# A change to a kernel

A Trainium2 kernel in raw Bass. Each change is traced through the code before it is run; then its result is given, and at the end why.

## The inputs

From the reference program:

~~~python
D_MODEL = 1024
BATCH = 1
SEQ = 256
DEPTH = 1
ATT_Q_HEADS = 8
ATT_KV_HEADS = 2
ATT_HEAD_DIM = 64
WINDOW = 128
ATT_BLOCK = 128
GLA_HEADS = 4
GLA_DK = 64
GLA_DV = 128
GLA_GATE_RANK = 16
GLA_GATE_NORMALIZER = 16.0
GLA_CHUNK = 64
N_EXPERTS = 32
TOP_K = 4
D_EXPERT = 1024
SWIGLU_LIMIT = 7.0
SWIGLU_ALPHA = 1.702
MOE_BLOCK = 128
NORM_EPS = 1e-6
ATT_WIDTH = ATT_Q_HEADS * ATT_HEAD_DIM
ATT_KV_WIDTH = ATT_KV_HEADS * ATT_HEAD_DIM
GLA_K_WIDTH = GLA_HEADS * GLA_DK
GLA_V_WIDTH = GLA_HEADS * GLA_DV
MIX_WIDTH = ATT_WIDTH + GLA_V_WIDTH
IN_SPLITS = (ATT_WIDTH, ATT_KV_WIDTH, ATT_KV_WIDTH, GLA_K_WIDTH, GLA_K_WIDTH, GLA_V_WIDTH, GLA_V_WIDTH, GLA_GATE_RANK)
IN_WIDTH = 2 * ATT_WIDTH + 2 * ATT_KV_WIDTH + 2 * GLA_K_WIDTH + 2 * GLA_V_WIDTH + GLA_GATE_RANK - ATT_WIDTH
D_FF = 2816
A_HEADS = 8
A_HEAD_DIM = 64
A_WIDTH = A_HEADS * A_HEAD_DIM
MOBA_BLOCK = 256
MOBA_TOPK = 3
Q_CHUNK = 64
G_GROUPS = 8
G_CHUNK = 128
G_WIDTH = 512
G_GROUP_DIM = G_WIDTH // G_GROUPS
def setup_inputs(seed=0):
    out = dict(first_inputs(seed))
    for name, value in second_inputs(seed + 1).items():
        if name != "x":
            out[name + "_2"] = value
    return out
def setup_inputs(seed=0):
    import zlib
    import numpy as np
    out = dict(_drawn_inputs(seed))
    spreads = {}
    factors = {'g_post_mix': 4.626,
     'g_post_ffn': 8.0,
     'g_gla_norm': 2.715,
     'sinks': 4.359,
     'b_router': 3.606,
     'b_mlp1': 7.807,
     'b_mlp2': 8.0,
     'ffn1_norm_2': 2.792,
     'mix_norm_2': 2.812,
     'gmlp_ln_g_2': 8.0,
     'gmlp_ln_b_2': 45.82,
     'gmlp_b_s_2': 3.798,
     'b_gate_2': 8.0,
     'ffn2_norm_2': 3.149}
    for name, (base, spread) in spreads.items():
        noise = np.random.default_rng([zlib.crc32(name.encode()), seed]).standard_normal(out[name].shape)
        drawn = base * np.exp(spread * noise) if base else spread * noise
        out[name] = __import__('jax').numpy.asarray(drawn.astype(out[name].dtype))
    for name, factor in factors.items():
        out[name] = (out[name] * factor).astype(out[name].dtype)
    return out
~~~

## The kernel

This version passes the check below. Parts that the changes do not touch are left out, as marked.

~~~python
from contextlib import ExitStack
import concourse.bass as bass
from concourse import mybir
F32 = mybir.dt.float32
F32R = mybir.dt.float32r
U32 = mybir.dt.uint32
I32 = mybir.dt.int32
ALU = mybir.AluOpType
ACT = mybir.ActivationFunctionType
AX = mybir.AxisListType
P = 128
S = 256
D = 1024
TT = S // P
KC = D // P
HALF = 512
EPS = 1e-6
NEG = -1e30
QH, KVH, HD = 8, 2, 64
# ... lines 20 to 22 left out
E, TOPK = 32, 4
CAP = 64
# ... lines 25 to 32 left out
RAW1, PAIRS1 = 5, 3
RAW, PAIRS = 4, 3
# ... lines 35 to 37 left out
C_MOE = N_MIX1
# ... lines 39 to 42 left out
def build(nc, a, out):
    ctx = ExitStack()
    with ctx:
        sb = lambda name, shape, dt=F32: ctx.enter_context(nc.sbuf_tensor(name, shape, dt))
        sem = lambda name: ctx.enter_context(nc.semaphore(name))
        PS = ctx.enter_context(nc.psum_tensor("PS", [P, 8, HALF], F32))
        X = sb("X", [P, TT, D])
        H = sb("H", [P, TT, D])
# ... lines 51 to 57 left out
        gains = sb("gains", [P, 4, D])
        ss = sb("ss", [P, TT])
        ident = sb("ident", [P, P])
# ... lines 61 to 64 left out
        before = sb("before", [P, P])
        ones = sb("ones", [P, P])
# ... lines 67 to 75 left out
            scr = experts.enter_context(nc.sbuf_tensor("scr", [P, 9440], F32))
            HT = experts.enter_context(nc.sbuf_tensor("HT", [P, KC, S], F32))
# ... lines 78 to 84 stand in the diff
        ring2 = sb("ring2", [P, RAW, 2048])
        w_hi, w_lo = sb("w_hi", [P, PAIRS, 2048], F32R), sb("w_lo", [P, PAIRS, 2048], F32R)
# ... lines 87 to 92 left out
        def cut(*shape, at, parts=P, of=None):
            n = 1
            for x in shape:
                n *= x
            v = (scr if of is None else of)[0:parts, at:at + n]
            if len(shape) == 1:
                return v
# ... lines 100 to 105 stand in the diff
        kT2 = cut(2, S, at=1024)
        va = cut(TT, P, at=1536)
# ... lines 108 to 113 left out
        apart = (cut(HALF, at=3848), cut(HALF, at=3848), cut(HALF, at=2816))
# ... lines 115 to 166 left out
        ssum = cut(8, at=384)
        G = cut(TT, E, at=392)
# ... lines 169 to 182 stand in the diff
        xsT = cut(4, 2, CAP, at=5296)
        selgT = cut(TT, P, at=5808)
        xg = cut(HALF, at=6064)[0:CAP, :]
        xl = cut(HALF, at=6576)[0:CAP, :]
        sg = cut(HALF, at=7088)[0:CAP, :]
        aa = cut(2, HALF, at=7600)[0:CAP]
        aT = cut(2, 4, CAP, at=8624)
        ys = gains[:, 0, 0:HALF]
# ... lines 191 to 196 left out
        weights_used = sem("weights_used")
# ... lines 198 to 200 left out
        load_gains2 = sem("load_gains2")
        load_bada2, load_gains1, load_gains3 = sem("load_bada2"), sem("load_gains1"), sem("load_gains3")
        load_moe, load_mix2, load_wr = sem("load_moe"), sem("load_mix2"), sem("load_wr")
# ... lines 204 to 208 left out
        ones_set, rows_ps, v_ready = sem("ones_set"), sem("rows_ps"), sem("v_ready")
        ada_sb = sem("ada_sb")
        ada_ps = sem("ada_ps")
        ada_ev = sem("ada_ev")
        mix_done, mix_w = sem("mix_done"), sem("mix_w")
        mix_x, mix_h = sem("mix_x"), sem("mix_h")
# ... lines 215 to 230 left out
        gla_pe, gla_dve, gla_act = sem("gla_pe"), sem("gla_dve"), sem("gla_act")
        r_pe, r_dve, r_act = sem("r_pe"), sem("r_dve"), sem("r_act")
# ... lines 233 to 237 left out
        row_ps, row_sg, row_fa, row_turn = sem("row_ps"), sem("row_sg"), sem("row_fa"), sem("row_turn")
# ... lines 239 to 257 left out
                self.sel = sem(tag + "sel")
                self.gather = sem(tag + "gather")
                self.xs = sem(tag + "xs")
                self.xsps = sem(tag + "xsps")
# ... lines 262 to 271 left out
        main, over = Passes("m_"), Passes("o_")
        main.used, main.landed, main.used0 = weights_used, landed, C_MOE
# ... lines 274 to 277 left out
        def raw(n):
            if n < C_MOE:
                return ring1[:, n % RAW1, :]
            return ring2[:, (n - C_FFN1) % RAW, :]
# ... lines 282 to 293 left out
        PROJ = [("gq",), ("ga",), ("gk",), ("gv", 0), ("gv", 1), ("akv",), ("aq", 0), ("aq", 1), ("gg", 0), ("gg", 1)]
        OUT = [("out", 2), ("out", 3), ("out", 0), ("out", 1)]
# ... lines 296 to 302 left out
        SPLIT1 = [LOAD1.index(key) for key in PROJ + OUT]
        used1 = lambda n: USE1.index(LOAD1[n]) + 1
        W_IN = {("gq",): 768, ("gk",): 1024, ("akv",): 512, ("aq", 0): 0, ("aq", 1): 256}
        def chunk_mix1(key):
            if key[0] == "ada":
                _, i, k = key
# ... lines 309 to 335 left out
        def _(sp):
            def load(n, chunk):
                view, src = chunk
                if n >= C_FFN1:
                    sp.wait_ge(lo_ready, n - C_FFN1 + 1)
                elif n >= RAW1:
                    left(n - RAW1)
                sp.dma_start(view(n)[:, :, 0:src.shape[2]], src).then_inc(landing(n)[0], 16)
            def left(n):
                if n in SPLIT1:
                    sp.wait_ge(lo1_ready, SPLIT1.index(n) + 1)
                else:
                    sp.wait_ge(weights_used, used1(n))
# ... lines 349 to 356 left out
            last_of = lambda slot: max(n for n in range(C_MOE) if n % RAW1 == slot)
            for j in range(N_MOE):
# ... lines 359 to 366 stand in the diff
                    sp.wait_ge(weights_used, i * N_MOE + (C_MOE + j + 1))
                    sp.dma_start(*expert_chunk(i + 1, j)).then_inc(landed[j], 16)
            sp.wait_ge(r_dve, R_LIST)
            n_over = sp.value_load(listi[0:1, 32:33], min_val=0, max_val=MAXOVER)
            sp.sem_inc(over_used, SLOTS)
            with sp.If(n_over > 0):
                with sp.Fori(0, n_over) as i:
                    e = sp.value_load(listi[0:1, bass.ds(i, 1)], min_val=0, max_val=E - 1)
                    for j in range(N_MOE):
                        sp.wait_ge(weights_used, C_FFN1 - N_MOE + j + 1)
                        sp.wait_ge(over_used, i * N_MOE + (j + 1))
                        sp.dma_start(*expert_chunk(e, j)).then_inc(over_landed[j], 16)
            def ffn(c0, wg, wu, wd):
                def put(n, dst, src, i):
                    need = n - C_FFN1 + 1
                    sp.wait_ge(lo_ready, need if i is None else i * (3 * FFN_UNROLL) + need)
                    sp.dma_start(dst(n), src).then_inc(landing(n)[0], 16)
# ... lines 384 to 393 left out
                with sp.Fori(0, FFN_LOOPS) as i:
# ... lines 395 to 397 left out
                for b in FFN_TAIL:
# ... lines 399 to 404 stand in the diff
            ffn(C_FFN1, a["ffn1_w_gate_2"][0], a["ffn1_w_up_2"][0], a["ffn1_w_down_2"][0])
# ... lines 406 to 408 left out
            for t in range(TT):
                for hf in range(2):
                    cols = slice(hf * HALF, (hf + 1) * HALF)
                    sp.wait_ge(out_ready, 2 * t + hf + 1)
                    sp.dma_start(out[0, t * P:(t + 1) * P, cols], H[:, t, cols]).then_inc(stored, 16)
            sp.wait_ge(stored, 16 * 2 * TT)
        @block.gpsimd
        def _(pool):
# ... lines 417 to 423 left out
            row = lambda v: v.partition_broadcast(P)
# ... lines 425 to 445 left out
            pool.wait_ge(weights_used, used1(in1("ga")))
            pool.dma_start(gb[:, 0:2], a["b_gla_gate"].rearrange("o (k p) -> p (o k)", p=P),
                           allow_slow_non_contiguous=True).then_inc(load_small, 16)
            pool.dma_start(ggn, row(a["g_gla_norm"][0])).then_inc(load_small, 16)
            pool.dma_start(vec[:, 136:144], row(a["sinks"][0])).then_inc(load_small, 16)
            pool.dma_start(brt, row(a["b_router"][0])).then_inc(load_small, 16)
            pool.dma_start(gup, a["w_gla_gate_up"][0]).then_inc(load_small, 16)
            pool.wait_ge(weights_used, used1(in1("gk")))
            for m in range(2, 6):
                pool.dma_start(mod[:, m, :], row(a["b_ada"][0, m * D:(m + 1) * D])).then_inc(load_bada2, 16)
            for m, g in ((1, "g_post_mix"), (2, "g_pre_ffn"), (3, "g_post_ffn")):
# ... lines 457 to 476 stand in the diff
            for m, g in ((3, "ffn2_norm_2"), (0, "final_norm_2")):
                src = a[g][0] if m == 3 else a[g]
                pool.dma_start(gains[:, m, :], row(src)).then_inc(load_gains3, 16)
# ... lines 480 to 485 left out
        def _(pe):
            def arrived(n):
                pe.wait_ge(*landing(n))
            def ada_part(i, ks, bank):
                for k in ks:
                    n = in1("ada", i, k)
                    arrived(n)
                    for g in range(4):
# ... lines 494 to 507 stand in the diff
                                      H[:, t, (4 * hf + k) * P:(4 * hf + k + 1) * P], ident[:])
# ... lines 509 to 514 left out
                pe.wait_ge(ht_lo, splits_before(stage) + 2 * t + hf + 1)
            def split(n, k, i=None):
# ... lines 517 to 523 stand in the diff
                    pe.wait_ge(lo_ready, need if i is None else i * (3 * FFN_UNROLL) + need)
                    pair = [w[:, at % PAIRS, :] for w in (w_hi, w_lo)]
                return [w.rearrange("p (k n) -> p k n", k=k) for w in pair]
            def stream(n):
                return (HT1_hi, HT1_lo) if n < C_MOE else (HT_hi, HT_lo)
            def product(dst, K, stationary, moving, first=True, last=True):
# ... lines 530 to 540 left out
            def two_cols(n, bank, i=None):
                pair = split(n, 8, i)
                cols_out(n, pair, 0, P, bank, 0)
                cols_out(n, pair, P, P, bank, S).then_inc(weights_used, 1)
            def half_rows(n, j, t, bank):
                half = [v[:, 4 * j:4 * j + 4, t * P:(t + 1) * P] for v in stream(n)]
# ... lines 547 to 551 left out
            def wide_tile(n, j, n_chunks, src, t, b0, ks=range(2)):
                hi, lo = split(n, 2)
# ... lines 554 to 561 left out
            def attention(z, fill):
                q, kk, kb, v, vc = ATTN[z]
                def scores(u):
                    n, par, blks = UNITS[u]
                    W = P * (n + 1)
                    if u >= 2:
                        pe.wait_ge(s_sc[z], u - 1)
                    for i, b in enumerate(blks):
                        mm = pe.matmul(PS[:, SCB + u % 2, i * W:(i + 1) * W],
                                       q[par * HD:(par + 1) * HD, b, n * P:(n + 1) * P],
                                       kk[par * HD:(par + 1) * HD, kb(b), 0:W], start=True, stop=True)
                    mm.then_inc(s_ps[z], 1)
                def turn_probs(u):
                    pe.wait_ge(s_p[z], u + 1)
                    if u >= 2:
                        pe.wait_ge(s_tev[z], u - 1)
                    for i in range(4):
                        mm = pe.transpose(PS[:, TPB + u % 2, i * P:(i + 1) * P],
                                          SCORES[z][:, u % 2, i * P:(i + 1) * P], ident[:])
                    mm.then_inc(s_tps[z], 1)
                def values(u):
                    n, par, blks = UNITS[u]
                    pe.wait_ge(s_tev[z], u + 1)
                    for i, b in enumerate(blks):
                        for kt in range(n + 1):
                            at = (i * (n + 1) + kt) * P
                            mm = pe.matmul(PS[par * HD:(par + 1) * HD, OB + b // 2, (b % 2) * S + n * P:(b % 2) * S + (n + 1) * P],
                                           v[:, kt, vc(b, par):vc(b, par) + HD], PROBT[z][:, u % 2, at:at + P],
                                           start=(kt == 0), stop=(kt == n))
                    mm.then_inc(s_o[z], 1)
                scores(0)
                scores(1)
                for u in range(NU):
                    fill(u)
                    turn_probs(u)
                    if u + 2 < NU:
                        scores(u + 2)
                    values(u)
# ... lines 600 to 615 left out
            hi, lo = split(in1("gq"), 8)
            for k in range(KC):
                pe.wait_ge(ht_lo, k + 1)
                for b, bank in enumerate((0, 3)):
                    cols = slice(b * P, (b + 1) * P)
# ... lines 621 to 626 left out
            pair = split(in1("gk"), 8)
# ... lines 628 to 653 left out
            pair = split(n, 8)
# ... lines 655 to 700 left out
            def turn_gated(pair):
# ... lines 702 to 705 left out
                mm.then_inc(gla_pe, 1)
            def beside(u):
                if u < 2:
# ... lines 709 to 711 left out
                    else:
                        pe.wait_ge(ada_sb, 2)
                else:
# ... lines 715 to 718 left out
                        turn_gated(0)
                    elif u == 5:
# ... lines 721 to 727 stand in the diff
            def out_tile(j, t):
                hi, lo = split(in1("out", j), 2)
                for k in range(2):
                    x_hi, x_lo = [x[:, 2 * j + k, t * P:(t + 1) * P] for x in mix]
                    for x, w in ((x_hi, hi), (x_hi, lo), (x_lo, hi)):
                        for h in range(2):
                            mm = pe.matmul(PS[:, 2 * t + h, :], x, w[:, k, h * HALF:(h + 1) * HALF],
                                           start=(j == 2 and k == 0 and x is x_hi and w is hi),
                                           stop=(j == 1 and k == 1 and x is x_lo))
                return mm
# ... lines 738 to 749 stand in the diff
            def turn_mixed(t):
# ... lines 751 to 767 stand in the diff
            pe.wait_ge(r_sel, 2)
            pe.matmul(PS[:, 5, E:2 * E], before[:], Sel[:, 1, :], start=False, stop=True, skip_group_check=True).then_inc(r_pe, 1)
# ... lines 770 to 784 stand in the diff
                    for h in range(2):
                        mm = pe.matmul(PS[:, 2 * t + h, :], selgT[h * CAP:(h + 1) * CAP, t, :],
                                       ys[h * CAP:(h + 1) * CAP, :], start=False, stop=last, skip_group_check=True)
                return mm
            def gather(s):
                for t in range(TT):
                    for h in range(2):
                        mm = pe.matmul(PS[h * CAP:(h + 1) * CAP, 7, :], sel[:, t, :], H[:, t, h * HALF:(h + 1) * HALF],
                                       start=(t == 0), stop=(t == 1))
                mm.then_inc(s.gather, 1)
            def turn_tokens(s):
                for j in range(2):
                    for k in range(2):
                        q = 2 * j + k
                        mm = pe.transpose(PS[:, 4, q * P:(q + 1) * P], xs[:, 2 * j * P + k:2 * (j + 1) * P:2], ident[:])
                mm.then_inc(s.xsps, 1)
            def expert_pass(s, i, opening=False):
# ... lines 802 to 823 left out
                for j in range(4):
                    w = chunk(j).rearrange("p k (h f c) -> p k h c f", h=2, c=2)
                    for k in range(2):
                        for h in range(2):
                            for c in range(2):
                                mm = pe.matmul(PS[c * CAP:(c + 1) * CAP, 4 + h, :], xsT[:, 2 * (j % 2) + k, j // 2, :],
# ... lines 830 to 832 left out
                    if opening and j == 1:
                        turn_gates()
# ... lines 835 to 848 stand in the diff
                second_matrix(0, range(4)).then_inc(s.used, 1)
                turn_hidden(1, 7)
                turn_tokens(s)
                for t in range(TT):
                    mm = pe.transpose(PS[:, 5, t * P:(t + 1) * P], selg[:, t].rearrange("p a b -> p (a b)"), ident[:])
# ... lines 854 to 856 left out
                second_matrix(1, range(2))
# ... lines 858 to 868 stand in the diff
            pe.wait_ge(main.xst, E + 1)
            pe.sem_inc(over.gather, 1)
            pe.sem_inc(over.xsps, 1)
# ... lines 872 to 877 left out
            pe.wait_ge(main.ys, E + 1)
            for t in range(TT):
                scatter((t,), last=True).then_inc(acc_done, 1)
            def ffn(c0, f, stage, first_tile):
                def wide(n, bank, i):
                    w_h, w_l = split(n, 8, i)
                    for m in range(2):
                        cols = slice(m * P, (m + 1) * P)
# ... lines 886 to 905 left out
                def down_tile(b, t, i=None, ms=range(2), first=False, last=False):
                    need = FB * f + b + 1
                    pe.wait_ge(ffn_a, need if i is None else i * FFN_UNROLL + need)
                    hi, lo = split(down_chunk(c0, b), 2, i)
# ... lines 910 to 922 left out
                def first_block():
                    for t in range(TT):
                        if t:
                            turn_tile(stage, t)
                        for u, n in enumerate((gate_chunk(c0, 0), up_chunk(c0, 0))):
                            pair = split(n, 8)
# ... lines 929 to 1040 left out
        def _(act):
# ... lines 1042 to 1046 left out
            def norm(stage, src):
                for t in range(TT):
                    act.activation(H[:, t, :], src(t), ACT.Square, accum_out=ss[:, t:t + 1]).then_inc(sq_ready, 1)
# ... lines 1050 to 1053 left out
            def squares(n, t, hf, src):
                cols = slice(hf * HALF, (hf + 1) * HALF)
                act.activation(H[:, t, cols], src, ACT.Square, scale=D ** -0.5,
                               accum_out=msq[:, t, hf:hf + 1]).then_inc(half_sq, 1)
            def x_squares(n, t, halves=range(2)):
                for hf in halves:
                    act.wait_ge(half_x, half_of(n - 1, t, hf))
                    squares(n, t, hf, X[:, t, hf * HALF:(hf + 1) * HALF])
# ... lines 1062 to 1064 left out
            def high1(at):
                n = SPLIT1[at]
# ... lines 1067 to 1073 stand in the diff
            def mixed_copy(t, hf):
                act.wait_ge(turn_ps, 4 + 2 * t + hf + 1)
                act.activation(HT[:, 4 * hf:4 * hf + 4, t * P:(t + 1) * P], bank4(4 + 2 * t + hf), ACT.Copy).then_inc(turn_act, 1)
# ... lines 1077 to 1082 left out
            def added_squares(t):
                for hf in range(2):
                    cols = slice(hf * HALF, (hf + 1) * HALF)
# ... lines 1086 to 1091 left out
            def turned_split(stage, dst=HT_hi, tiles=range(TT)):
                for t in tiles:
                    for hf in range(2):
                        act.wait_ge(turn_ps, 4 * stage + 2 * t + hf + 1)
                        act.activation(dst[:, 4 * hf:4 * hf + 4, t * P:(t + 1) * P], bank4(4 + 2 * t + hf),
                                       ACT.Copy).then_inc(ht_hi, 1)
            def bank4(b):
# ... lines 1099 to 1105 stand in the diff
                    act.wait_ge(s_sc[z], u + 1)
                    if z == 0:
                        act.activation(am[:, u % 2, 3, 0:len(blks)], am[:, u % 2, 3, 0:len(blks)], ACT.Exp)
                    for i in range(len(blks)):
                        p = SCORES[z][:, u % 2, i * W:(i + 1) * W]
                        ins = act.activation(p, p, ACT.Exp, bias=am[:, u % 2, 1, i:i + 1], accum_out=am[:, u % 2, 2, i:i + 1])
                    ins.then_inc(s_exp[z], 1)
                def evac(u):
                    act.wait_ge(s_tps[z], u + 1)
                    if u >= 2:
                        act.wait_ge(s_o[z], u - 1)
                    act.activation(PROBT[z][:, u % 2, :], PS[:, TPB + u % 2, :], ACT.Copy).then_inc(s_tev[z], 1)
                exps(0)
                for u in range(1, NU):
# ... lines 1120 to 1125 stand in the diff
                fill(6)
                for b in range(2):
                    act.activation(dst[:, 2 * b:2 * b + 2, :], bank2(OB + b), ACT.Copy).then_inc(s_oev[z], 1)
            def ada(i):
                act.wait_ge(weights_used, used1(in1("ada", i, KC - 1)))
                act.activation(apart[i], PS[:, (0, 7, 1)[i], :], ACT.Copy).then_inc(ada_sb, 1)
            act.dma_start(rows0[0:KC, :], a["c"].rearrange("o (k p) -> (o k) p", p=P)).then_inc(load_c, 16)
            act.dma_start(rows0[KC:2 * KC, :], a["g_pre_mix"][0].rearrange("(k p) -> k p", p=P)).then_inc(load_c, 16)
            act.dma_start(rows0[2 * KC:4 * KC, :], a["b_ada"][0, 0:2 * D].rearrange("(k p) -> k p", p=P)).then_inc(load_c, 16)
# ... lines 1135 to 1168 left out
            act.wait_ge(weights_used, used1(in1("gv", 1)))
            for t in range(TT):
                act.activation(gv[:, t, :], PS[:, 4 + t, :], ACT.Copy).then_inc(ev1_act, 1)
            high1(7)
            act.wait_ge(gla_pe, 3)
            act.activation(k2t.rearrange("p t c -> p (t c)"), PS[:, 3, :], ACT.Copy).then_inc(gla_act, 1)
# ... lines 1175 to 1177 left out
            act.wait_ge(gla_pe, 5)
# ... lines 1179 to 1182 left out
            ins.then_inc(gla_act, 1)
            act.wait_ge(gla_dve, G_VAR)
            act.activation(gst, gst, ACT.Sqrt).then_inc(gla_act, 1)
            def beside(u):
                if u == 1:
# ... lines 1188 to 1200 stand in the diff
            mixed_squares(0)
            mixed_root(1)
# ... lines 1203 to 1208 left out
            added_squares(1)
            mixed_root(4)
# ... lines 1211 to 1217 stand in the diff
                               ACT.Copy).then_inc(bias_hi, 1)
            act.wait_ge(r_neg, TT)
# ... lines 1220 to 1222 left out
            ins.then_inc(r_act, 1)
            def gathered(s, n):
                act.wait_ge(s.gather, n)
                act.activation(xs, PS[:, 7, :], ACT.Copy).then_inc(s.xs, 1)
            def turned_tokens(s, n):
                act.wait_ge(s.xsps, n)
                act.activation(xsT.rearrange("p q h n -> p (q h n)"), PS[:, 4, :], ACT.Copy).then_inc(s.xst, 1)
            def expert_pass(s, i):
# ... lines 1231 to 1233 left out
                def hidden(h, bank):
                    act.wait_ge(s.aps[h], i + 1)
                    act.activation(aT[:, h].rearrange("p a b -> p (a b)"), PS[:, bank, 0:256], ACT.Copy).then_inc(s.at[h], 1)
                sigmoid(0)
                gathered(s, i + 2)
# ... lines 1239 to 1241 left out
                turned_tokens(s, i + 2)
                act.wait_ge(s.selps, i + 1)
# ... lines 1244 to 1253 stand in the diff
                expert_pass(main, i)
            act.wait_ge(main.ys, E + 1)
            act.sem_inc(over.ys, 1)
# ... lines 1257 to 1372 left out
        def _(dve):
# ... lines 1374 to 1380 left out
            def bank2(b):
                return PS[:, b, :].rearrange("p (k n) -> p k n", k=2)
# ... lines 1383 to 1403 left out
            def add_expert_half(t, hf):
                dve.tensor_tensor(hcol(X[:, t], hf), hcol(X[:, t], hf), hcol(H[:, t], hf), ALU.add).then_inc(half_x, 1)
# ... lines 1406 to 1409 left out
            def turned_split(stage, hi=HT_hi, lo=HT_lo, tiles=range(TT)):
                for t in tiles:
                    for hf in range(2):
                        part = lambda T: T[:, 4 * hf:4 * hf + 4, t * P:(t + 1) * P]
                        dve.wait_ge(ht_hi, splits_before(stage) + 2 * t + hf + 1)
                        dve.tensor_tensor(part(lo), bank4(4 + 2 * t + hf), part(hi).bitcast(F32),
# ... lines 1416 to 1422 stand in the diff
            def attention_low(z, hi, lo):
                for b in range(2):
                    dve.wait_ge(s_oev[z], b + 1)
                    rows = slice(2 * b, 2 * b + 2)
                    dve.tensor_tensor(lo[:, rows, :], bank2(OB + b), hi[:, rows, :].bitcast(F32),
                                      ALU.subtract).then_inc(s_olo, 1)
            def ada(m):
# ... lines 1430 to 1436 stand in the diff
                    W, nh = P * (n + 1), len(blks)
                    s3 = SCORES[z][:, u % 2, :].rearrange("p (i w) -> p i w", w=W)
                    mask = MASKS[z][n][:].unsqueeze(1).to_broadcast([P, nh, W])
                    mx, neg, _, sink, _ = [am[:, u % 2, x, 0:nh] for x in range(5)]
                    dve.wait_ge(s_ps[z], u + 1)
                    if u >= 2:
                        dve.wait_ge(s_tps[z], u - 1)
                    link(dve.scalar_tensor_tensor(out=s3, in0=PS[:, SCB + u % 2, :].rearrange("p (i w) -> p i w", w=W),
                                                  scalar=HD ** -0.5, in1=mask, op0=ALU.mult, op1=ALU.add))
                    link(dve.tensor_reduce(mx, s3, AX.X, ALU.max))
                    if z == 0:
                        snk = sinkb[:, blks[0]:blks[0] + nh, par]
                        link(dve.tensor_tensor(mx, mx, snk, ALU.max))
                        dve.tensor_tensor(sink, snk, mx, ALU.subtract)
                    dve.tensor_scalar(neg, mx, -1.0, None, ALU.mult).then_inc(s_sc[z], 1)
                def probs(u):
                    n, par, blks = UNITS[u]
                    W, nh = P * (n + 1), len(blks)
                    _, _, sm, sink, inv = [am[:, u % 2, x, 0:nh] for x in range(5)]
                    s3 = SCORES[z][:, u % 2, :].rearrange("p (i w) -> p i w", w=W)
                    dve.wait_ge(s_exp[z], u + 1)
                    if z == 0:
                        link(dve.tensor_tensor(sm, sm, sink, ALU.add))
                    link(dve.reciprocal(inv, sm))
                    dve.tensor_tensor(s3, s3, inv.unsqueeze(2).to_broadcast([P, nh, W]), ALU.mult).then_inc(s_p[z], 1)
                for u in range(2):
                    masked(u)
                    first(u)
                for u in range(NU):
                    probs(u)
                    early(u)
                    if u + 2 < NU:
                        masked(u + 2)
                    fill(u)
# ... lines 1471 to 1565 left out
            def heads(u):
                if u == 0:
                    dve.wait_ge(gla_act, 6)
                    dve.tensor_scalar(gst, gst, 1.0 / DV, EPS, ALU.mult, ALU.add).then_inc(gla_dve, 1)
                else:
                    dve.wait_ge(gla_act, 7)
# ... lines 1572 to 1579 left out
            def beside(u):
                if u == 2:
                    dve.wait_ge(ev1_act, 4)
                    dve.wait_ge(gla_dve, G_OG)
                    for par in range(2):
                        gate = gg.rearrange("p t (b a v) -> p a t b v", a=2, b=2)[:, par]
# ... lines 1586 to 1598 stand in the diff
            low1(13)
            dve.wait_ge(load_gains1, 3 * 16)
            dve.wait_ge(ada_ev, 2)
            dve.tensor_tensor(gains[:, 1, :], gains[:, 1, :], mod[:, 2, :], ALU.mult)
            ada(3)
            dve.memset(G, 0.0)
# ... lines 1605 to 1607 left out
            dve.wait_ge(ada_ev, 6)
# ... lines 1609 to 1612 left out
            dve.wait_ge(ada_ev, 8)
# ... lines 1614 to 1698 left out
            row = lambda v: v[0:1]
# ... lines 1700 to 1757 left out
            def low_part(n, part):
                at, cols = n - C_FFN1, slice(part * D, (part + 1) * D)
# ... lines 1760 to 1770 left out
            def ffn(c0, f):
                def hidden(b, i=None):
                    plus = lambda n, k: n if i is None else i * k + n
                    hi, lo = [v[:, b % 2].rearrange("p a b -> p (a b)") for v in (fa_hi, fa_lo)]
# ... lines 1775 to 1797 left out
                def first_product(t):
                    cols = slice(t * S, (t + 1) * S)
                    dve.wait_ge(row_sg, TT * f + t + 1)
                    dve.tensor_tensor(fa[:, cols], fs[:, cols], PS[:, t, S:2 * S], ALU.mult).then_inc(row_fa, 1)
                def first_split(t):
                    src = PS[:, 2 + t, 0:S].rearrange("p (m n) -> p m n", m=2)
                    hi, lo = [v[:, 0, :, t * P:(t + 1) * P] for v in (fa_hi, fa_lo)]
# ... lines 1805 to 1830 left out
            weigh_expert_half(1, 0)
# ... lines 1832 to 1838 stand in the diff
            turned_split(2, tiles=(0,))
            mean(1, 1)
            inverse(1, 1)
            scaled(1, gains[:, 1], half_h)
# ... lines 1843 to 1845 left out
            dve.wait_ge(tile_done, 1)
# ... lines 1847 to 1852 stand in the diff
            add(1, 0.5)
# ... lines 1854 to 1856 left out
            scaled(1, gains[:, 2], half_h)
# ... lines 1858 to 1860 left out
            for c, dst in enumerate((q2T, q2T, k2T, k2T)):
                dve.wait_ge(weights_used, C_MIX2 + 5 + c)
                dve.tensor_copy(dst[:, 2 * (c % 2):2 * (c % 2) + 2, :], bank2(4 + c)).then_inc(ev2_dve, 1)
# ... lines 1864 to 1868 left out
            def gate(s):
# ... lines 1870 to 1876 stand in the diff
            dve.wait_ge(ev2_act, 4)
# ... lines 1878 to 1896 left out
            for g in range(GG):
                src = PS[:, 6 + g // 4, (g % 4) * P:(g % 4 + 1) * P].rearrange("p (t d) -> p t d", t=TT)
                cols = slice(g * HD, (g + 1) * HD)
# ... lines 1900 to 1989 left out
~~~

## The check

Each version is built for the chip and then run in the instruction-level simulator with its race detector on. The run must end, and the outputs must be finite and agree with the reference within bounds. A version can fail by a data race, a semaphore race, a deadlock, NaN or inf, wrong values, a read of memory that it has not written, or a refusal by the build. The simulator fills memory that was never written with NaN and refuses most reads of bytes that still belong to an earlier tile.

## Change 1, to the kernel above

~~~diff
--- before.py
+++ after.py
@@ -78,7 +78,7 @@
         with ExitStack() as first_mixer:
             sb1 = lambda name, shape, dt=F32: first_mixer.enter_context(nc.sbuf_tensor(name, shape, dt))
             ring1 = sb1("ring1", [P, RAW1, 2048])
-            w1_hi, w1_lo = sb1("w1_hi", [P, PAIRS1, 2048], F32R), sb1("w1_lo", [P, PAIRS1, 2048], F32R)
+            w1 = sb1("w1", [P, PAIRS1, 2, 2048], F32R)
             HT1_lo = sb1("HT1_lo", [P, KC, S], F32R)
             sb1("scr_mixer1", [P, 9440])
             HT1_hi = sb1("HT1_hi", [P, KC, S], F32R)
@@ -100,6 +100,9 @@
             names = "abcd"[:len(shape)]
             return v.rearrange(f"p ({' '.join(names)}) -> p {' '.join(names)}",
                                **{c: x for c, x in zip(names[1:], shape[1:])})
+        def pair1(at):
+            place = (at + 1) % PAIRS1
+            return w1[:, place, 0, :], w1[:, place, 1, :]
         modf = mod[:].rearrange("p a b -> p (a b)")
         Hf = H[:].rearrange("p a b -> p (a b)")
         qT = cut(4, S, at=0)
@@ -169,14 +172,14 @@
         Sel = cut(TT, E, at=456)
         oh = cut(TT, TOPK, E, at=520)
         rk = cut(TT, E + 1, at=776)
-        GT = cut(S, at=844)[0:E, :]
+        GT = cut(P, at=844)
         cnt = cut(E, at=1100)
         nb = cut(E, at=1132)
         cum = cut(E, at=1164)
         grid = cut(MAXOVER, E, at=1224)[0:1]
         listf = cut(40, at=1736)[0:1, :]
         b1 = cut(2 * D, at=6576)
-        b2 = cut(D, at=3824)[0:E, :]
+        b2 = cut(HALF, at=3824)
         selg = cut(TT, 2, CAP, at=4848)
         sel = cut(TT, CAP, at=5104)
         xs = cut(HALF, at=1800)
@@ -359,8 +362,10 @@
                 for slot in (2 * j, 2 * j + 1):
                     if slot < RAW1:
                         left(last_of(slot))
-                if 2 * j + 1 >= RAW1:
-                    sp.wait_ge(weights_used, C_MOE)
+                    elif slot < RAW1 + 2 * PAIRS1:
+                        sp.wait_ge(weights_used, used1(in1(*OUT[1 + (slot - RAW1) // 2])))
+                    else:
+                        sp.wait_ge(weights_used, C_MOE)
                 sp.dma_start(*expert_chunk(0, j)).then_inc(landed[j], 16)
             with sp.Fori(0, E - 1) as i:
                 for j in range(N_MOE):
@@ -399,6 +404,8 @@
                     gate_up(b)
                     down(b - 1)
                 down(FB - 1)
+            sp.wait_ge(mix_h, 2 * TT)
+            sp.dma_start(gains[:, 1, :], a["ffn1_norm_2"][0].partition_broadcast(P)).then_inc(load_gains2, 16)
             sp.wait_ge(over_used, n_over * N_MOE + RING_2)
             sp.wait_ge(weights_used, C_FFN1 - N_MOE + RING_2)
             sp.sem_inc(lo_ready, RAW)
@@ -457,20 +464,21 @@
                 pool.dma_start(gains[:, m, :], row(a[g][0])).then_inc(load_gains1, 16)
             pool.wait_ge(s_o[0], NU)
             pool.dma_start(wr, kp(a["w_router"][0])).then_inc(load_wr, 16)
+            for g in range(4):
+                pool.dma_start(b1[g * E:(g + 1) * E, :], a["b_mlp1"][0]).then_inc(load_moe, 16)
             pool.wait_ge(ada_ps, N_ADA_PS)
             for g in range(4):
-                pool.dma_start(b1[g * E:(g + 1) * E, :], a["b_mlp1"][0]).then_inc(load_moe, 16)
-            pool.dma_start(b2, a["b_mlp2"][0]).then_inc(load_moe, 16)
-            pool.wait_ge(mix_h, 2 * TT)
-            for m, g in ((1, "ffn1_norm_2"), (2, "mix_norm_2")):
-                pool.dma_start(gains[:, m, :], row(a[g][0])).then_inc(load_gains2, 16)
+                pool.dma_start(b2[g * E:(g + 1) * E, :],
+                               a["b_mlp2"][0][:, (g % 2) * HALF:(g % 2 + 1) * HALF]).then_inc(load_moe, 16)
+            pool.wait_ge(row_ps, 2)
+            pool.dma_start(gains[:, 2, :], row(a["mix_norm_2"][0])).then_inc(load_mix2, 16)
             pool.dma_start(wsr, a["gmlp_w_s_2"][0].rearrange("g i j -> i g j")).then_inc(load_mix2, 16)
             pool.dma_start(bgate, row(a["b_gate_2"][0])).then_inc(load_mix2, 16)
             pool.dma_start(lng, row(a["gmlp_ln_g_2"][0])).then_inc(load_mix2, 16)
             pool.dma_start(lnb, row(a["gmlp_ln_b_2"][0])).then_inc(load_mix2, 16)
             pool.dma_start(bsT, a["gmlp_b_s_2"][0].rearrange("g i -> i g"),
                            allow_slow_non_contiguous=True).then_inc(load_mix2, 16)
-            pool.wait_ge(load_mix2, 5 * 16)
+            pool.wait_ge(load_mix2, 6 * 16)
             pool.affine_select(out=wsr, in_=wsr, compare_op=ALU.is_ge, fill=0.0, base=0,
                                pattern=[[0, GG], [-1, P]], channel_multiplier=1).then_inc(m2_pool, 1)
             pool.wait_ge(half_x, 2 * 2 * TT)
@@ -494,14 +502,16 @@
                         mm = pe.matmul(PS[32 * g:32 * g + 32, bank, :], cb[:, k, :], raw(n)[:, g * HALF:(g + 1) * HALF],
                                        start=(k == 0), stop=(k == KC - 1))
                     mm.then_inc(weights_used, 1)
-            def ada_sum(m):
-                pe.wait_ge(ada_sb, m // 2 + 1)
-                if m > 2:
-                    pe.wait_ge(ada_ev, 2 * (m - 2))
-                for h in range(2):
-                    g = 32 * (2 * (m % 2) + h)
-                    pe.matmul(PS[:, 6 + h, :], ones[g:g + 1, :], apart[m // 2][g:g + 1, :],
+            def ada_sum(third):
+                pe.wait_ge(ada_sb, third + 1)
+                if third > 1:
+                    pe.wait_ge(ada_ev, 4 * (third - 1))
+                for q in range(4):
+                    pe.matmul(PS[:, 4 + q, :], ones[32 * q:32 * q + 1, :], apart[third][32 * q:32 * q + 1, :],
                               start=True, stop=True).then_inc(ada_ps, 1)
+            def keep_busy(n, bank):
+                for _ in range(n):
+                    pe.matmul(PS[:, bank, 0:P], ident[:], ones[:], start=True, stop=True)
             def turn_half(t, hf):
                 for k in range(4):
                     mm = pe.transpose(PS[:, 4 + 2 * t + hf, k * P:(k + 1) * P],
@@ -517,7 +527,7 @@
                 if n < C_MOE:
                     at = SPLIT1.index(n)
                     pe.wait_ge(lo1_ready, at + 1)
-                    pair = [w[:, at % PAIRS1, :] for w in (w1_hi, w1_lo)]
+                    pair = pair1(at)
                 else:
                     at = n - C_FFN1
                     need = RAW + at + 1
@@ -721,7 +731,6 @@
                         pe.wait_ge(mix_lo, 1)
                         turn_gated(1)
             attention(0, beside)
-            ada_sum(2)
             pe.wait_ge(ada_sb, 3)
             pe.wait_ge(mix_lo, 2)
             mix = (HT1_hi, HT1_lo)
@@ -738,12 +747,11 @@
             out_tile(2, 0)
             pe.wait_ge(s_olo, 2)
             out_tile(2, 1).then_inc(weights_used, 1)
-            ada_sum(3)
+            ada_sum(1)
             out_tile(3, 0)
             out_tile(3, 1).then_inc(weights_used, 1)
-            ada_sum(4)
+            ada_sum(2)
             out_tile(0, 0)
-            ada_sum(5)
             out_tile(1, 0).then_inc(mix_done, 1)
             out_tile(0, 1).then_inc(weights_used, 1)
             out_tile(1, 1).then_inc(weights_used, 1)
@@ -751,17 +759,22 @@
                 for hf in range(2):
                     pe.wait_ge(mix_h, 2 * t + hf + 1)
                     turn_half(t, hf)
+                    keep_busy(2, 6 if t == 0 else 4)
             def logits(t, copied):
                 for k in range(KC):
                     if k % 4 == 0:
                         pe.wait_ge(*copied[k // 4])
                     mm = pe.matmul(PS[:, t, 0:E], HT[:, k, t * P:(t + 1) * P], wr[:, k, :], start=(k == 0), stop=(k == KC - 1))
                 mm.then_inc(r_lg, 1)
+            keep_busy(3, 4)
             turn_mixed(0)
+            keep_busy(4, 6)
             pe.wait_ge(load_wr, 16)
             logits(0, ((turn_act, 1), (turn_dve, 1)))
+            keep_busy(8, 7)
             turn_mixed(1)
             logits(1, ((turn_act, 2), (turn_act, 3)))
+            keep_busy(6, 7)
             pe.wait_ge(r_sel, 1)
             pe.matmul(PS[:, 5, 0:E], before[:], Sel[:, 0, :], start=True, stop=True)
             pe.matmul(PS[:, 5, E:2 * E], ones[:], Sel[:, 0, :], start=False, stop=False, skip_group_check=True)
@@ -770,15 +783,16 @@
             for t in range(TT):
                 mm = pe.matmul(PS[:, 6, 0:E], ones[:], Sel[:, t, :], start=(t == 0), stop=(t == 1))
             mm.then_inc(r_pe, 1)
+            keep_busy(2, 7)
             def turn_gates():
                 pe.wait_ge(r_dve, R_G)
-                for t in range(TT):
-                    mm = pe.transpose(PS[0:E, 3, t * P:(t + 1) * P], G[:, t, :], ident[:])
+                for g in range(4):
+                    mm = pe.matmul(PS[g * E:(g + 1) * E, 3, 0:P], G[:, g // 2, :], ident[:], start=True, stop=True)
                 mm.then_inc(r_pe, 1)
-            def second_bias(t):
+            def second_bias():
                 pe.wait_ge(r_act, 2)
-                for h in range(2):
-                    pe.matmul(PS[:, 2 * t + h, :], GT[:, t * P:(t + 1) * P], b2[:, h * HALF:(h + 1) * HALF],
+                for g in range(4):
+                    pe.matmul(PS[:, g, :], GT[g * E:(g + 1) * E, :], b2[g * E:(g + 1) * E, :],
                               start=True, stop=False, skip_group_check=True)
             def scatter(tiles, last=False):
                 for t in tiles:
@@ -835,14 +849,13 @@
                 pe.wait_ge(s.sel, i + 2)
                 gather(s)
                 if opening:
-                    second_bias(0)
+                    second_bias()
+                    keep_busy(4, 6)
                 else:
                     pe.wait_ge(s.ys, i + 1)
                     scatter((0,))
                 turn_hidden(0, 6)
-                if opening:
-                    second_bias(1)
-                else:
+                if not opening:
                     scatter((1,))
                 chunk(4)
                 pe.wait_ge(s.at[0], i + 1)
@@ -858,11 +871,19 @@
                 pe.wait_ge(s.selt, i + 1)
                 second_matrix(1, range(2, 4)).then_inc(s.used, 1)
             pe.wait_ge(main.sel, 1)
-            gather(main)
-            pe.wait_ge(main.xs, 1)
-            turn_tokens(main)
+            for j in range(2):
+                for k in range(2):
+                    for h in range(2):
+                        at = (2 * (2 * j + k) + h) * CAP
+                        cols = slice(h * HALF + 2 * j * P + k, h * HALF + 2 * (j + 1) * P, 2)
+                        for t in range(TT):
+                            mm = pe.matmul(PS[:, 4, at:at + CAP], H[:, t, cols], sel[:, t, :],
+                                           start=(t == 0), stop=(t == TT - 1))
+            mm.then_inc(main.xsps, 1)
+            pe.sem_inc(main.gather, 1)
+            keep_busy(4, 2)
             pe.wait_ge(bias_lo, 2)
-            pe.wait_ge(load_moe, 5 * 16)
+            pe.wait_ge(load_moe, 8 * 16)
             expert_pass(main, 0, opening=True)
             with pe.Fori(1, E) as i:
                 expert_pass(main, i)
@@ -1067,7 +1088,7 @@
                 act.wait_ge(*landing(n))
                 if at >= PAIRS1:
                     act.wait_ge(weights_used, used1(SPLIT1[at - PAIRS1]))
-                hi, value = w1_hi[:, at % PAIRS1, :], raw(n)
+                hi, value = pair1(at)[0], raw(n)
                 if n == in1("ga"):
                     hi, value = [v.rearrange("p (k n) -> p k n", k=8)[:, :, 0:RANK] for v in (hi, value)]
                 act.activation(hi, value, ACT.Copy).then_inc(hi1_ready, 1)
@@ -1099,7 +1120,7 @@
                 return PS[:, b, :].rearrange("p (k n) -> p k n", k=4)
             def bank2(b):
                 return PS[:, b, :].rearrange("p (k n) -> p k n", k=2)
-            def attention(z, dst, fill):
+            def attention(z, dst, fill, behind=lambda u: None):
                 def exps(u):
                     n, par, blks = UNITS[u]
                     W = P * (n + 1)
@@ -1120,6 +1141,7 @@
                     exps(u)
                     fill(u - 1)
                     evac(u - 1)
+                    behind(u - 1)
                 evac(NU - 1)
                 fill(5)
                 act.wait_ge(s_o[z], NU)
@@ -1188,13 +1210,18 @@
                     act.wait_ge(weights_used, used1(in1("gg", 1)))
                     for t in range(TT):
                         act.activation(gg[:, t, :], PS[:, t, :], ACT.Silu).then_inc(ev1_act, 1)
-                elif u in (4, 5):
-                    act.wait_ge(gla_pe, u + 2)
-                    act.activation(HT1_hi[:, 2 * u - 4:2 * u - 2, :], bank2(0), ACT.Copy).then_inc(gla_act, 1)
-                    high1(u + 6)
-            attention(0, HT1_hi, beside)
-            ada(2)
-            for at in range(12, 14):
+                elif u == 4:
+                    gated_copy(0)
+            def gated_copy(pair):
+                act.wait_ge(gla_pe, 6 + pair)
+                act.activation(HT1_hi[:, 4 + 2 * pair:6 + 2 * pair, :], bank2(0), ACT.Copy).then_inc(gla_act, 1)
+            def behind(u):
+                if u == 4:
+                    high1(10)
+                    ada(2)
+                    gated_copy(1)
+            attention(0, HT1_hi, beside, behind)
+            for at in range(11, 14):
                 high1(at)
             warm(ACT.Sqrt)
             act.wait_ge(mix_done, 1)
@@ -1211,7 +1238,7 @@
             warm(ACT.Exp)
             mixed_copy(1, 0)
             mixed_copy(1, 1)
-            act.wait_ge(load_moe, 5 * 16)
+            act.wait_ge(load_moe, 8 * 16)
             for c in range(2):
                 rows = slice(c * CAP, (c + 1) * CAP)
                 act.activation(b1s[rows].rearrange("p h f -> p (h f)"), b1[rows].rearrange("p (f c) -> p c f", c=2)[:, c, :],
@@ -1244,10 +1271,10 @@
                 act.activation(selgT.rearrange("p a b -> p (a b)"), PS[:, 5, 0:S], ACT.Copy).then_inc(s.selt, 1)
                 act.wait_ge(s.used, i * N_MOE + (s.used0 + N_MOE))
                 act.activation(ys, PS[:, 6, :], ACT.Copy).then_inc(s.ys, 1)
-            gathered(main, 1)
+            act.sem_inc(main.xs, 1)
             turned_tokens(main, 1)
             act.wait_ge(r_pe, 3)
-            act.activation(GT, PS[0:E, 3, 0:S], ACT.Copy).then_inc(r_act, 1)
+            act.activation(GT, PS[:, 3, 0:P], ACT.Copy).then_inc(r_act, 1)
             act.sem_inc(over.xs, 1)
             act.sem_inc(over.xst, 1)
             with act.Fori(0, E) as i:
@@ -1416,7 +1443,7 @@
                                           ALU.subtract).then_inc(ht_lo, 1)
             def low1(at):
                 dve.wait_ge(hi1_ready, at + 1)
-                hi, lo, value = w1_hi[:, at % PAIRS1, :], w1_lo[:, at % PAIRS1, :], raw(SPLIT1[at])
+                hi, lo, value = *pair1(at), raw(SPLIT1[at])
                 if SPLIT1[at] == in1("ga"):
                     hi, lo, value = [v.rearrange("p (k n) -> p k n", k=8)[:, :, 0:RANK] for v in (hi, lo, value)]
                 dve.tensor_tensor(lo, value, hi.bitcast(F32), ALU.subtract).then_inc(lo1_ready, 1)
@@ -1430,7 +1457,7 @@
                 for h in range(2):
                     dve.wait_ge(ada_ps, 2 * (m - 2) + h + 2)
                     half = mod[:, m, h * HALF:(h + 1) * HALF]
-                    dve.tensor_tensor(half, PS[:, 6 + h, :], half, ALU.add).then_inc(ada_ev, 1)
+                    dve.tensor_tensor(half, PS[:, 4 + 2 * (m % 2) + h, :], half, ALU.add).then_inc(ada_ev, 1)
             def attention(z, fill, early=lambda u: None, first=lambda u: None):
                 def masked(u):
                     n, par, blks = UNITS[u]
@@ -1586,13 +1613,15 @@
                         ins = dve.tensor_tensor(og[:, par], og[:, par], gate, ALU.mult)
                     ins.then_inc(gla_dve, 1)
                 elif u >= 4:
+                    if u == 5:
+                        low1(10)
                     dve.wait_ge(gla_act, A_MIXT - 5 + u)
                     rows = slice(2 * u - 4, 2 * u - 2)
                     dve.tensor_tensor(HT1_lo[:, rows, :], bank2(0), HT1_hi[:, rows, :].bitcast(F32),
                                       ALU.subtract).then_inc(mix_lo, 1)
-                    low1(6 + u)
             attention(0, beside, first=heads)
             attention_low(0, HT1_hi, HT1_lo)
+            low1(11)
             dve.wait_ge(load_bada2, 4 * 16)
             low1(12)
             ada(2)
@@ -1832,7 +1861,7 @@
             mean(1, 0)
             add_expert_half(1, 0)
             inverse(1, 0)
-            dve.wait_ge(load_gains2, 2 * 16)
+            dve.wait_ge(load_gains2, 16)
             scaled(0, gains[:, 1], half_h)
             weigh_expert_half(1, 1)
             add_expert_half(1, 1)
@@ -1847,6 +1876,7 @@
             add(0, 0.5)
             mean(2, 0)
             inverse(2, 0)
+            dve.wait_ge(load_mix2, 6 * 16)
             scaled(0, gains[:, 2], half_h)
             turned_split(3, tiles=(0,))
             dve.wait_ge(weights_used, C_FFN1 + N_FFN)
@@ -1870,7 +1900,6 @@
                 dve.wait_ge(weights_used, C_GATE2 + 2 * s + 2)
                 b = bgate[:, s * HALF:(s + 1) * HALF].unsqueeze(1).to_broadcast([P, TT, HALF])
                 dve.tensor_tensor(gt[s // 2][:, s % 2], PS[:, 0:2, :], b, ALU.add).then_inc(g2_dve, 1)
-            dve.wait_ge(load_mix2, 5 * 16)
             attention(1, lambda u: low(C_GATE2 + 2 + u), lambda u: gate(u // 2) if u % 2 else None)
             attention_low(1, att_hi, att_lo)
             low(C_BR2)
~~~

### Trace

1. Hunks, in order.
- `w1_hi`/`w1_lo` become `w1` [P,3,2,2048], reached through `pair1(at)`, place (at+1)%3.
- `GT` becomes 128 partitions by 128; `b2` becomes 128 partitions by 512.
- SP: expert 0 slots 5 to 10 wait on single output chunks; `gains[:,1]` is loaded by SP on `load_gains2`.
- Pool: `b1` earlier, `b2` in four DMAs, `gains[:,2]` onto `load_mix2`, count 6.
- PE: `ada_sum(third)` into banks 4 to 7; `keep_busy(n, bank)` added in many places; `turn_gates` and `second_bias` by quadrant; first gather writes bank 4 directly.
- ACT: `behind`, `gated_copy`, `ada(2)` and `high1(10)`, `high1(11)` moved; `GT` copy; counts 8*16.
- DVE: `pair1`, ada banks, `low1(10)`, `low1(11)` moved, waits for gains.

2. Weight places. `SPLIT1` has 10 projections, then `OUT`, so out 2,3,0,1 are at = 10,11,12,13. Places: 10 gives 11%3=2, 11 gives 0, 12 gives 1, 13 gives 2. In the order ring1, w1, HT1_lo, slots 5,6 are place 0, 7,8 place 1, 9,10 place 2, 11 HT1_lo. SP waits `OUT[1 + (slot - RAW1) // 2]`: slots 5,6 wait `OUT[1]` (at 11), 7,8 `OUT[2]` (12), 9,10 `OUT[3]` (13), the last user of each place. Slot 11 waits `C_MOE`. PE's use follows `lo1_ready`, hence the ACT and DVE writes. This closes. `w1` has the same total size as before.

3. Moved splits. Could ACT block at `behind(4)`? It comes after `evac(4)`, so PE can finish `values(4)` and enter `beside(5)`. `gated_copy(1)` needs `turn_gated(1)`, which needs `mix_lo` 1 from DVE's trip 4. DVE's trip 5 runs `low1(10)` after `high1(10)`, which ACT issues before `ada(2)`. `high1(13)` waits for out 2's use, and PE reaches that after `s_olo` 2, before `ada_sum(1)`. The printed waits hold no cycle. The load order and the earlier tenants of `apart[2]` at 2816 are in lines left out.

4. The new ada sums. `ada_sum(1)` writes banks 4+q from rows 32q; DVE reads bank `4 + 2 * (m % 2) + h`: m=2 banks 4,5; m=3 banks 6,7. The waits `2 * (m - 2) + h + 2` are 2,3,4,5, so one increment precedes them, and the four new increments come in that order. `ada_sum(2)` waits `ada_ev` 4, so banks 4 to 7 have been read for m=2 and m=3. It then writes m=4 into banks 4,5 and m=5 into 6,7. DVE's route to `ada(3)` is low1(11), low1(12), ada(2), low1(13), none needing a later PE instruction. This part closes.

5. Who protects the m=4 sum after that? The next PE instructions are `out_tile(0, 0)`, `out_tile(1, 0)`, `out_tile(0, 1)`, `out_tile(1, 1)`, on banks 0 to 3. Then come the definitions, and `keep_busy(3, 4)` before `turn_mixed(0)`. Each call writes `PS[:, 4, 0:P]`, start=True, with ident.T @ ones, which is 1.0 in every element.
DVE's m=4, h=0 read is `PS[:, 4 + 2 * (m % 2) + h, :]` = bank 4, columns 0 to 511, including 0 to 127. The question is whether PE waits for it.
The printed `out_tile` waits only through `split`, on `lo1_ready` up to 14. The fourteenth increment is `low1(13)`, which DVE issues before `ada(3)`, so before any m=4 read. `ada_sum(2)` waits `ada_sb` 3, which ACT raises, and `ada_ev` 4, which m=2 and m=3 supply. `keep_busy` has no wait, and the first `mix_h` wait stands inside `turn_mixed(0)`, after these three writes.
Could the m=4 read come before `ada_sum(2)`? No: it must wait for `ada_ps` 6, raised by that call. The call to `ada(4)` is in a line left out, but `dve.wait_ge(ada_ev, 6)` after `ada(3)` requires its two increments, which `ada` raises.
Thus the DVE read and the later PE write touch the same bytes with no semaphore path from read to write. The Trainium skill's PSUM page says the hardware does not arbitrate between TensorE and VectorE on one bank and quadrant and asks for semaphore guarding by bank. The output matmuls give the DVE time, but time is not an order.

6. The other `keep_busy` calls. In `turn_mixed(0)` bank 6 follows a `mix_h` wait on DVE's later work, and bank 4 in `turn_mixed(1)` follows the copies that `logits(0)` waited for. Bank 7 with 8 calls likewise follows `mix_h`; whether `ada(5)` precedes `mix_h` is in lines left out. Bank 7 with 6 calls follows `logits(1)`, which waited for `turn_act` 3. These do not weaken step 5.

7. Gates. `turn_gates` puts G[:, g//2] transposed at partitions 32g of bank 3; ACT copies all 128 partitions to `GT`. `second_bias` uses rows 32g of `GT` and `b2` for bank g = 2t+h, with `b2` half g%2. It waits `r_act` 2, after ACT's bank 3 read. The row tiles go to different banks, so the row tile rule is kept.

8. First gather. `at = (2 * (2 * j + k) + h) * CAP` is the q,h,n order of `xsT`; the last column slice 769:1024:2 has 128 entries. Each pair of matmuls finishes before the next start, and clearing bits leaves the data. `main.gather` and `main.xs` are raised by hand to keep later counts. `load_moe` is 4+4 DMAs, matching 8*16.

9. Gains. SP loads `gains[:, 1]` after all four `mix_h`, and DVE waits 16. `load_mix2` has six DMAs, and DVE waits 96 before `gains[:, 2]`. The hidden `row_ps` use cannot be traced further.

10. Weighing. Most regrouping is consistent. The definite fault is `keep_busy(3, 4)` overwriting bank 4 with no order against DVE's m=4 read. The missing edge holds on every schedule, whereas wrong values need PE to arrive before that read is over. The race detector is expected to report it.

Verdict before the run: it fails with a data race (chance of passing: 12 in 100).

### Result

The version failed with a data race.

~~~text
PsumBankConflict: PSUM bank conflict (core 0): PE WRITE(PS) and the earlier DVE READ(PS) both use PSUM bank 4, partitions 0-31, and nothing orders them: the earlier instruction is DVE instruction #147 and engine PE is only synchronized with DVE instructions through #143.
Prior Instruction I-5517 : DVE TensorTensor wait:S[ada_ps]>=6 out=[dt.float32@mod_set+4096:[[6144, 128], [1, 512]]] in=[dt.float32@PS_set+2048:[[4096, 128], [1, 512]], dt.float32@mod_set+4096:[[6144, 128], [1, 512]]] op=AluOpType.add  update:S[ada_ev]++1
Current Instruction I-1462 :  PE Matmult out=[dt.float32@PS_set+2048:[[4096, 128], [1, 128]]] in=[dt.float32@ones_set:[[128, 128], [1, 128]], dt.float32@ident_set:[[128, 128], [1, 128]]] start_tensor_calc=True stop_tensor_calc=True tile_size=(128, 128) tile_position=(0, 0) 
~~~

## Trying a fix

Step 5 found this. I-5517, DVE #147, is the m=4, h=0 read of bank 4; I-1462 is `keep_busy(3, 4)`. PE knows DVE only through #143. PE must wait on `ada_ev`; count 8 also orders the later fills of banks 6 and 7.

~~~diff
--- before.py
+++ after.py
@@ -767,4 +767,5 @@
                     mm = pe.matmul(PS[:, t, 0:E], HT[:, k, t * P:(t + 1) * P], wr[:, k, :], start=(k == 0), stop=(k == KC - 1))
                 mm.then_inc(r_lg, 1)
+            pe.wait_ge(ada_ev, 8)
             keep_busy(3, 4)
             turn_mixed(0)
~~~

Six `ada` half reads up to m=5 raise `ada_ev` to 8 after m=2 starts it, two per m, so the wait puts every read of banks 4 to 7 before the fills. PE has already issued `ada_sum(2)` and all output tiles, so a cycle would need `ada(5)` behind a turned tile, which is unlikely although its call is left out. The main risk is a later fault that the first one hid, perhaps in `row_ps` or the gates. Chance of passing: 77 in 100.

The patched version passed the check.

The run confirms that `ada_ev` 8 closes the bank 4 race and that PE's wait ends; the patched version was not run on a chip. The patch cures the fault. Count 5 would order bank 4; 8 also gives up overlap of the first fills with the m=4, h=1 read and the m=5 reads. Whether banks 6 and 7 needed it rests on left-out lines. Eight half reads raise the count in all, two for each of m=2 to m=5; the try's six are those after m=2.

## Why change 1 failed

The deciding rule is in the Trainium skill's PSUM page: TensorE and VectorE need ordering per bank and quadrant. Before the change there was no `keep_busy`, the ada sums stood in banks 6 and 7, and the `turn_half` write to bank 4 stood behind `mix_h`.

On a chip. By that page an overlap raises an error and mostly gives the reader wrong data. By the code, a busy matmul that finishes before the read puts ones in columns 0 to 127 in place of the sums. The timing on a chip was not measured.

The trace in hindsight. Step 5 decided it and holds.

Step 5 placed `ada(4)` in a left-out line; the message confirms the read. Step 6 left open whether `ada(5)` precedes `mix_h`. In the patched version the wait for 8 makes that doubt moot; in the failing one it stays unsettled by the printed lines. The doubts left in steps 3 and 9, on hidden load order, earlier tenants of `apart[2]` and `row_ps`, close for the simulator, since the patched version keeps those lines and passes.

To carry over. When dummy matmuls are added to keep TensorE busy, check that each one is ordered after the earlier VectorE and ScalarE accesses to its PSUM bank in the quadrants it writes, especially when the same change moves other results into that bank.
